# A change to a kernel

A Trainium2 kernel in Tile. Each change is traced through the code before it is run; then its result is given, and at the end why.

## The inputs

From the reference program:

~~~python
D_MODEL = 1024
BATCH = 1
SEQ = 4096
DEPTH = 1
CHUNK = 64
Q_BLOCK = 128
FOX_HEADS = 8
FOX_HEAD_DIM = 64
FOX_WIDTH = FOX_HEADS * FOX_HEAD_DIM
RET_HEADS = 4
RET_HEAD_DIM = 128
RET_WIDTH = RET_HEADS * RET_HEAD_DIM
D_MIX = FOX_WIDTH + RET_WIDTH
SPLIT_SIZES = [FOX_WIDTH, FOX_WIDTH, FOX_WIDTH, FOX_WIDTH, FOX_HEADS, RET_WIDTH, RET_WIDTH, RET_WIDTH, RET_WIDTH]
D_IN = sum(SPLIT_SIZES)
ROPE_BASE = 10000.0
NORM_EPS = 1e-6
GN_EPS = 1e-5
kernel_name = "hybrid_fox_retention_block"
_drawn_inputs = setup_inputs
def setup_inputs(seed: int = 0) -> dict:
    key = jax.random.key(seed)
    kx, kg1, kin, kfb, kout, kg2 = jax.random.split(key, 6)
    x = jax.random.normal(kx, (BATCH, SEQ, D_MODEL), jnp.float32)
    pre_norm_gain = 1.0 + 0.02 * jax.random.normal(kg1, (DEPTH, D_MODEL), jnp.float32)
    w_in = jax.random.normal(kin, (DEPTH, D_MODEL, D_IN), jnp.float32) * (D_MODEL ** -0.5)
    fox_forget_bias = jnp.linspace(1.0, 6.0, FOX_HEADS, dtype=jnp.float32)[None, :] + 0.01 * jax.random.normal(kfb, (DEPTH, FOX_HEADS), jnp.float32)
    w_out = jax.random.normal(kout, (DEPTH, D_MIX, D_MODEL), jnp.float32) * (D_MIX ** -0.5)
    post_norm_gain = 1.0 + 0.02 * jax.random.normal(kg2, (DEPTH, D_MODEL), jnp.float32)
    return {"x": x, "pre_norm_gain": pre_norm_gain, "w_in": w_in, "fox_forget_bias": fox_forget_bias, "w_out": w_out, "post_norm_gain": post_norm_gain}
def setup_inputs(seed=0):
    import zlib
    import numpy as np
    out = dict(_drawn_inputs(seed))
    spreads = {}
    factors = {}
    for name, (base, spread) in spreads.items():
        noise = np.random.default_rng([zlib.crc32(name.encode()), seed]).standard_normal(out[name].shape)
        drawn = base * np.exp(spread * noise) if base else spread * noise
        out[name] = __import__('jax').numpy.asarray(drawn.astype(out[name].dtype))
    for name, factor in factors.items():
        out[name] = (out[name] * factor).astype(out[name].dtype)
    return out
~~~

## The kernel

This version passes the check below.

~~~python
import math
from contextlib import ExitStack
import concourse.bass as bass
import concourse.tile as tile
from concourse import mybir
from concourse._compat import with_exitstack
F32 = mybir.dt.float32
F32R = mybir.dt.float32r
F16 = mybir.dt.float16
BF16 = mybir.dt.bfloat16
AF = mybir.ActivationFunctionType
ALU = mybir.AluOpType
AX = mybir.AxisListType
D = 1024
KT = 8
FH = 8
RH = 4
NEG = -1.0e30
NORM_EPS = 1e-6
GN_EPS = 1e-5
PSHIFT = 24.0
PASSES = ((0, 0), (0, 1), (1, 0))
COST_MM = 216.0
PLO_POOL = (1,)
@with_exitstack
def kernel_body(
    ctx: ExitStack,
    tc: tile.TileContext,
    x: bass.AP,
    pre_gain: bass.AP,
    w_in: bass.AP,
    fbias: bass.AP,
    w_out: bass.AP,
    post_gain: bass.AP,
    rope: bass.AP,
    cst: bass.AP,
    chunk_decay,
    out: bass.AP,
):
    nc = tc.nc
    S = x.shape[1]
    NT = S // 128
    NB = S // 512
    x2 = x[0]
    w2 = w_in[0]
    wo2 = w_out[0]
    out2 = out[0]
    KC = max(8, NB + 1)
    BUFS = dict(w=8, xt=8, kc=KC, vt=KC, s4=6, xq=4, lq=2, s2=8, z1=4, pf=2, ph=4, pl=4, sm=12, cc=2, st=4, pv=2, gen=2)
    sbp = ctx.enter_context(tc.tile_pool(name="sbp", bufs=1))
    psp = ctx.enter_context(tc.tile_pool(name="psp", bufs=1, space=bass.MemoryType.PSUM))
    drp = ctx.enter_context(tc.tile_pool(name="drp", bufs=1, space=bass.MemoryType.DRAM))
    cnt = [0]
    def SB(tag, shape, dt=F32):
        cnt[0] += 1
        return sbp.tile(shape, dt, tag=tag, name=f"{tag}_{cnt[0]}", bufs=BUFS.get(tag, 1))
    def PS(tag):
        cnt[0] += 1
        return psp.tile([128, 512], F32, tag=tag, name=f"{tag}_{cnt[0]}", bufs=BUFS[tag])
    def DR(name, shape, dt=F32):
        return drp.tile(shape, dt, tag=name, name=name)
    def f32(ap):
        return ap.bitcast(F32)
    def mm(o, lhsT, rhs, start, stop):
        nc.tensor.matmul(out=o, lhsT=lhsT, rhs=rhs, start=start, stop=stop, skip_group_check=True)
    def dma(o, i):
        nc.sync.dma_start(out=o, in_=i)
    chains = []
    def spawn(gen):
        if next(gen, None) is not None:
            chains.append(gen)
    def tick():
        for c in list(chains):
            if next(c, None) is None:
                chains.remove(c)
    done = set()
    def until(key):
        while key not in done:
            assert chains, key
            tick()
    def flush():
        while chains:
            tick()
    def tt(o, a, b, op):
        nc.vector.tensor_tensor(out=o, in0=a, in1=b, op=op)
    def ts(o, a, s1, s2, op0, op1):
        nc.vector.tensor_scalar(out=o, in0=a, scalar1=s1, scalar2=s2, op0=op0, op1=op1)
    def stt(o, a, s, b, op0, op1):
        nc.vector.scalar_tensor_tensor(out=o, in0=a, scalar=s, in1=b, op0=op0, op1=op1)
    XT = DR("XT", [NB, KT, 128, 2, 512])
    QL = [DR(f"QL{h}", [2, 64, S]) for h in range(FH)]
    KL = [DR(f"KL{h}", [2, 64, S]) for h in range(FH)]
    CK = DR("CK", [3, FH, S])
    ZO = DR("ZO", [3, 512])
    VD = [DR(f"VD{g}", [4, 128, NT, 129], F16) for g in range(2)]
    ZD = [DR(f"ZD{g}", [4, 128, NT, 64]) for g in range(2)]
    MX = [DR(f"MX{b}", [KT, 128, 4, 128]) for b in range(NB)]
    NC1 = 256 + RH * 128 + 2 * RH
    csb = SB("csb", [128, NC1])
    tri = csb[:, 0:128]
    idf = csb[:, 128:256]
    dpt = csb[:, 256 : 256 + RH * 128].rearrange("p (h i) -> p h i", h=RH)
    kdec = csb[:, 256 + RH * 128 : 256 + RH * 128 + RH]
    epsp = csb[:, 256 + RH * 128 + RH : NC1]
    idb = SB("idb", [128, 128], BF16)
    maskT = SB("maskT", [128, 128], BF16)
    maskM = SB("maskM", [128, 128], BF16)
    gain = SB("gain", [128, KT])
    fbb = SB("fbb", [128, FH])
    nhalf = SB("nhalf", [128, 4])
    vsc = [SB(f"vsc{g}", [128, 2]) for g in range(2)]
    state = [SB(f"state{h}", [128, 5, 128]) for h in range(2)]
    def setup():
        dma(gain, pre_gain[0].rearrange("(k p) -> p k", p=128))
        dma(csb, cst[:, 0:NC1])
    def setup2():
        dma(fbb, fbias[0:1, :].to_broadcast([128, FH]))
        nc.vector.memset(nhalf, -0.5)
        mk = SB("s2", [128, 2, 128])
        dma(mk, cst[:, NC1 : NC1 + 256].rearrange("p (a i) -> p a i", a=2))
        zo = SB("s2", [3, 512])
        nc.vector.memset(zo, 1.0)
        nc.vector.memset(zo[0:1], 0.0)
        dma(ZO, zo)
        on = SB("s2", [FH, 512])
        nc.vector.memset(on, 1.0)
        for b in range(NB):
            dma(CK[0, :, b * 512 : (b + 1) * 512], on)
        nc.vector.tensor_copy(out=idb, in_=idf)
        nc.vector.tensor_copy(out=maskT, in_=mk[:, 0, :])
        nc.vector.tensor_copy(out=maskM, in_=mk[:, 1, :])
    def w_raw(g, k):
        rows = slice(k * 128, (k + 1) * 128)
        raw = SB("s4", [128, 1024 + (FH if g == 0 else 0)])
        if g == 4:
            dma(raw, wo2[rows, :])
            return raw
        base = 0 if g < 2 else 2048 + FH
        src = w2[rows, base : base + 2048].rearrange("p (s c) -> p s c", s=4)[:, :, (g % 2) * 256 : (g % 2) * 256 + 256]
        if g == 0:
            dma(raw[:, 0:768].rearrange("p (s c) -> p s c", s=3), src[:, 0:3])
            dma(raw[:, 768:776], w2[rows, 2048 : 2048 + FH])
            dma(raw[:, 776:1032], src[:, 3])
        else:
            dma(raw.rearrange("p (s c) -> p s c", s=4), src)
        return raw
    def w_split(g, k, raw):
        wt = SB("w", [128, 2, 1024 + FH], F32R)
        n = raw.shape[1]
        hi, lo = wt[:, 0, 0:n], wt[:, 1, 0:n]
        if g == 4:
            nc.scalar.copy(out=hi, in_=raw)
            tt(lo, raw, f32(hi), ALU.subtract)
        else:
            gk = gain[:, k : k + 1]
            nc.scalar.activation(out=hi, in_=raw, func=AF.Copy, scale=gk)
            stt(lo, raw, gk, f32(hi), ALU.mult, ALU.subtract)
        return wt
    def v_scale(g, W):
        mk = SB("sm", [128, KT])
        for k in range(KT):
            nc.vector.tensor_reduce(out=mk[:, k : k + 1], in_=f32(W[k][:, 0, 512:768]), axis=AX.X, op=ALU.max, apply_absolute_value=True)
            if k + 1 < KT:
                yield 1
        m1 = SB("sm", [128, 1])
        nc.vector.tensor_reduce(out=m1, in_=mk, axis=AX.X, op=ALU.max)
        yield 1
        p = PS("gen")
        nc.tensor.transpose(p[0:1, 0:128], m1, idf)
        m2 = SB("sm", [1, 1])
        nc.vector.tensor_reduce(out=m2, in_=p[0:1, 0:128], axis=AX.X, op=ALU.max)
        yield 1
        ts(m2, m2, 1e-30, 1.0 / 32.0, ALU.max, ALU.mult)
        yield 1
        p2 = PS("gen")
        mm(p2[:, 0:1], tri[0:1, :], m2, True, True)
        yield 1
        nc.vector.tensor_copy(out=vsc[g][:, 1:2], in_=p2[:, 0:1])
        nc.vector.reciprocal(out=vsc[g][:, 0:1], in_=p2[:, 0:1])
        yield 1
        ts(vsc[g][:, 0:1], vsc[g][:, 0:1], 0.5, None, ALU.mult, ALU.bypass)
        done.add(("vsc", g))
    def a_load(b, n0, n1, tag="s4"):
        xs = []
        for t in range(n0, n1):
            xt_ = SB(tag, [128, D])
            dma(xt_, x2[b * 512 + t * 128 : b * 512 + (t + 1) * 128, :])
            xs.append(xt_)
        return xs
    def ptt(o, a, b, op):
        nc.gpsimd.tensor_tensor(out=o, in0=a, in1=b, op=op)
    def rstd_of(ss, n, scale, eps):
        v, r, a = (SB("sm", [128, 4])[:, 0:n] for _ in range(3))
        nc.gpsimd.tensor_scalar(out=v, in0=ss[:, 0:n], scalar1=scale, scalar2=eps, op0=ALU.mult, op1=ALU.add)
        ptt(r, v, nhalf[:, 0:n], ALU.pow)
        ptt(a, r, r, ALU.mult)
        ptt(a, a, v, ALU.mult)
        nc.gpsimd.tensor_scalar(out=a, in0=a, scalar1=-0.5, scalar2=1.5, op0=ALU.mult, op1=ALU.add)
        ptt(r, r, a, ALU.mult)
        return r
    def a_norm(xs, key):
        n = len(xs)
        ss = SB("sm", [128, 4])
        for t in range(n):
            junk = SB("s2", [128, D], BF16)
            nc.scalar.activation(out=junk, in_=xs[t], func=AF.Square, accum_out=ss[:, t : t + 1])
            yield 1
        r = rstd_of(ss, n, 1.0 / D, NORM_EPS)
        yield 1
        yield 1
        for t in range(n):
            ts(xs[t], xs[t], r[:, t : t + 1], None, ALU.mult, ALU.bypass)
            if t == n - 1:
                done.add(key)
            yield 1
    def split_bank(p, o):
        nc.scalar.copy(out=o[:, 0, :], in_=p)
        tt(o[:, 1, :], p, f32(o[:, 0, :]), ALU.subtract)
    def a_k(b, xs, t0, k, X):
        if t0 == 0:
            X.append(SB("kc" if b % 2 == 0 else "xt", [128, 2, 512], F32R))
        o = X[k]
        n = len(xs)
        until(("a", b, t0))
        p = PS("gen")
        for t in range(n):
            nc.tensor.transpose(p[:, t * 128 : (t + 1) * 128], xs[t][:, k * 128 : (k + 1) * 128], idf)
        sl = slice(t0 * 128, (t0 + n) * 128)
        nc.scalar.copy(out=o[:, 0, sl], in_=p[:, 0 : n * 128])
        yield 1
        tt(o[:, 1, sl], p[:, 0 : n * 128], f32(o[:, 0, sl]), ALU.subtract)
        if t0 + n == 4:
            done.add(("x", b, k))
            for _ in range(3):
                yield 1
            dma(XT[b, k], f32(o))
    def xt_load(b, k):
        o = SB("xt", [128, 2, 512], F32R)
        dma(f32(o), XT[b, k])
        return o
    def unit(outs, lhs, rhss):
        for k in range(KT):
            for i, (pw, px) in enumerate(PASSES):
                for o, r in zip(outs, rhss):
                    mm(o, lhs(k, pw, px), r(k, pw, px), k == 0 and i == 0, k == KT - 1 and i == 2)
            yield k
    def unit_T(W, X, col, p):
        return unit([p], lambda k, pw, px: W[k][:, pw, col : col + 128], [lambda k, pw, px: X[k][:, px, :]])
    def unit_N(W, X, t, cols, ps):
        return unit(
            ps,
            lambda k, pw, px: X[k][:, px, t * 128 : (t + 1) * 128],
            [lambda k, pw, px, c=c: W[k][:, pw, c[0] : c[1]] for c in cols],
        )
    def evac_qk(p, g, b, j):
        ih = 1 if j < 2 else 0
        if g == 0:
            hi, lo = SB("xq", [128, 512], F32R), SB("lq", [128, 512], F32R)
        else:
            st = SB("s4", [128, 2, 512], F32R)
            hi, lo = st[:, ih, :], st[:, 1 - ih, :]
        nc.scalar.copy(out=hi, in_=p)
        yield 1
        tt(lo, p, f32(hi), ALU.subtract)
        for _ in range(3):
            yield 1
        dst = QL if j < 2 else KL
        sl = slice(b * 512, (b + 1) * 512)
        for a in range(2):
            h = 4 * g + 2 * (j % 2) + a
            ps = slice(a * 64, (a + 1) * 64)
            if g == 0:
                dma(dst[h][ih, :, sl], f32(hi[ps]))
                dma(dst[h][1 - ih, :, sl], f32(lo[ps]))
            else:
                dma(dst[h][:, :, sl].rearrange("w p t -> p w t"), f32(st[ps]))
        stored.add((j, g, b))
    def fox_stage():
        vst = SB("s4", [128, 4, 4, 129], F16)
        nc.gpsimd.memset(vst[:, :, :, 64:65], 1.0)
        return vst, [None]
    def evac_vz(pv_, pz, g, b, t, vst, zst, pf_=None, ff=None):
        if t % 2 == 0:
            zst[0] = SB("s2", [128, 4, 2, 64])
        zs = zst[0]
        until(("vsc", g))
        f = vsc[g][:, 0:1]
        pvh = pv_.rearrange("p (h d) -> p h d", h=4)
        nc.scalar.activation(out=vst[:, :, t, 0:64], in_=pvh, func=AF.Copy, scale=f)
        th = SB("z1", [128, 256])
        nc.scalar.activation(out=th, in_=pz, func=AF.Tanh, scale=0.5)
        if pf_ is not None:
            tt(ff[:, t, :], pf_, fbb, ALU.add)
        yield 1
        stt(vst[:, :, t, 65:129], pvh, f, vst[:, :, t, 0:64], ALU.mult, ALU.subtract)
        stt(zs[:, :, t % 2, :], th.rearrange("p (h d) -> p h d", h=4), 1.0, pz.rearrange("p (h d) -> p h d", h=4), ALU.add, ALU.mult)
        for _ in range(3):
            yield 1
        if t % 2:
            dma(ZD[g][:, :, 4 * b + t - 1 : 4 * b + t + 1, :].rearrange("h p t d -> p h (t d)"), zs.rearrange("p h t d -> p h (t d)"))
        if t == 3:
            stored.add(("v", g, b))
            dma(VD[g][:, :, 4 * b : 4 * b + 4, :].rearrange("h p t d -> p h (t d)"), vst.rearrange("p h t d -> p h (t d)"))
    def forget_block(b, ff):
        n = 4 * FH
        f = ff.rearrange("p t h -> p (t h)")
        a = SB("sm", [128, n])
        e = SB("sm", [128, n])
        y = SB("sm", [128, n])
        q = SB("sm", [128, n])
        y2 = SB("sm", [128, n])
        yield 1
        yield 1
        stt(a, f, -1.0, f, ALU.mult, ALU.min)
        yield 1
        nc.scalar.activation(out=e, in_=a, func=AF.Exp)
        yield 1
        ts(y, e, 2.0, None, ALU.add, ALU.bypass)
        yield 1
        nc.vector.reciprocal(out=y, in_=y)
        yield 1
        tt(y, y, e, ALU.mult)
        yield 1
        tt(y2, y, y, ALU.mult)
        yield 1
        ts(q, y2, 1.0 / 17.0, None, ALU.mult, ALU.bypass)
        for c in (15.0, 13.0, 11.0, 9.0, 7.0, 5.0, 3.0):
            yield 1
            stt(q, q, 1.0 / c, y2, ALU.add, ALU.mult)
        yield 1
        stt(q, q, 1.0, y, ALU.add, ALU.mult)
        ts(a, f, 0.0, None, ALU.min, ALU.bypass)
        yield 1
        lf = SB("sm", [128, 4, FH])
        stt(lf.rearrange("p t h -> p (t h)"), q, -2.0, a, ALU.mult, ALU.add)
        yield 1
        yield 1
        p = PS("gen")
        for t in range(4):
            mm(p[0:FH, t * 128 : (t + 1) * 128], lf[:, t, :], tri, t == 0, t == 3)
        yield 1
        c = SB("s2", [FH, 512])
        carry = carries[-1]
        for t in range(4):
            sl = slice(t * 128, (t + 1) * 128)
            if t == 0 and carry is None:
                nc.vector.tensor_copy(out=c[:, sl], in_=p[0:FH, sl])
            else:
                prev = carry[:, 511:512] if t == 0 else c[:, t * 128 - 1 : t * 128]
                ts(c[:, sl], p[0:FH, sl], prev, None, ALU.add, ALU.bypass)
            yield 1
        carries.append(c)
        hi, lo = SB("s2", [FH, 512], F32R), SB("s2", [FH, 512], F32R)
        nc.scalar.activation(out=hi, in_=c, func=AF.Copy, scale=-8.0)
        yield 1
        stt(lo, c, -8.0, f32(hi), ALU.mult, ALU.subtract)
        for _ in range(3):
            yield 1
        dma(CK[1, :, b * 512 : (b + 1) * 512], f32(hi))
        dma(CK[2, :, b * 512 : (b + 1) * 512], f32(lo))
        stored.add(("c", b))
    carries = [None]
    stored = set()
    def phase_f0():
        setup()
        xs = a_load(0, 0, 4, "xt")
        raws = [w_raw(0, 0), w_raw(0, 1)]
        setup2()
        spawn(a_norm(xs, ("a", 0, 0)))
        flush()
        W = []
        X = []
        banks = [PS("st"), PS("st"), PS("st"), PS("st")]
        units = []
        vs = v_scale(0, W)
        for k in range(KT):
            W.append(w_split(0, k, raws[k]))
            if k + 2 < KT:
                raws.append(w_raw(0, k + 2))
            if k == KT - 2 and NB > 1:
                xa = a_load(1, 0, 2)
            spawn(a_k(0, xs, 0, k, X))
            tick()
            if k == 0:
                units = [unit_T(W, X, j * 128, banks[j]) for j in range(4)]
            until(("x", 0, k))
            for u in units:
                next(u)
            next(vs)
        chains.append(vs)
        for j in range(4):
            spawn(evac_qk(banks[j], 0, 0, j))
            tick()
        for b in range(NB):
            more = b + 1 < NB
            nX = []
            todo = []
            if more:
                if b:
                    xa = a_load(b + 1, 0, 2)
                xb = a_load(b + 1, 2, 4)
                todo = [(xa, 0, k) for k in range(KT)] + [(xb, 2, k) for k in range(KT)]
            ff = SB("sm", [128, 4, FH])
            ticks = [0 if b else 16]
            def f0_tick():
                ticks[0] += 1
                n = ticks[0]
                tick()
                if more:
                    if n == 9 or (b == 0 and n == 17):
                        spawn(a_norm(xa, ("a", b + 1, 0)))
                    if n == 18:
                        spawn(a_norm(xb, ("a", b + 1, 2)))
                    if n >= 28 and (n % 2 == 0 or b == 0) and todo:
                        xs, t0, k = todo.pop(0)
                        spawn(a_k(b + 1, xs, t0, k, nX))
            if b:
                for k in range(KT):
                    until(("x", b, k))
                for j in range(4):
                    p = PS("st")
                    for k in unit_T(W, X, j * 128, p):
                        f0_tick()
                    spawn(evac_qk(p, 0, b, j))
            vst, zst = fox_stage()
            if not more:
                flush()
                load_ready()
                for n in range(min(4, NB)):
                    load_x(n)
                for n in range(2):
                    load_lq(n)
            for t in range(4):
                pa = PS("st")
                pb = PS("pv")
                last = not more and t == 3
                for k in unit_N(W, X, t, ((512, 776), (776, 1032)), [pa[:, 0:264], pb[:, 0:256]]):
                    f0_tick()
                    if last:
                        f1.pre(k)
                spawn(evac_vz(pa[:, 0:256], pb[:, 0:256], 0, b, t, vst, zst, pa[:, 256:264], ff))
                if not more and t < 2:
                    for _ in max_tiles(t):
                        f0_tick()
            assert not todo
            spawn(forget_block(b, ff))
            X = nX
    class Group:
        def __init__(self, g):
            self.g = g
            self.W, self.X, self.raws = [], [], []
            self.done = 0
        def pre(self, k):
            self.raws.append(w_raw(self.g, k))
            if k >= 2:
                self.W.append(w_split(self.g, k - 2, self.raws[k - 2]))
            if self.g < 4:
                self.X.append(xt_load(0, k))
        def finish_pre(self):
            for k in (KT - 2, KT - 1):
                self.W.append(w_split(self.g, k, self.raws[k]))
    f1, r0, r1, og = Group(1), Group(2), Group(3), Group(4)
    nxt_group = {1: r0, 2: r1, 3: og}
    def group_blocks(G):
        X = G.X
        for b in range(NB):
            nX = []
            def hook(k, b=b, nX=nX):
                if b + 1 < NB:
                    nX.append(xt_load(b + 1, k))
                else:
                    nxt_group[G.g].pre(k)
            yield b, X, hook
            G.done = b + 1
            X = nX
    def fill_f1():
        G = f1
        G.finish_pre()
        W = G.W
        yield 20000.0
        for b, X, hook in group_blocks(G):
            for j in range(4):
                if b == 0 and j == 1:
                    spawn(v_scale(1, W))
                p = PS("gen")
                for k in unit_T(W, X, j * 128, p):
                    yield 3 * COST_MM
                spawn(evac_qk(p, 1, b, j))
            vst, zst = fox_stage()
            for t in range(4):
                p = PS("gen")
                for k in unit_N(W, X, t, ((512, 1024),), [p]):
                    if t == 3:
                        hook(k)
                    yield 3 * COST_MM
                spawn(evac_vz(p[:, 0:256], p[:, 256:512], 1, b, t, vst, zst))
    def rope_evac(p, rp, o, key):
        t2 = SB("s2", [128, 512])
        tt(o, p, rp[:, 0, :], ALU.mult)
        yield 1
        tt(t2[0:64], p[64:128], rp[0:64, 1, :], ALU.mult)
        yield 1
        tt(t2[64:128], p[0:64], rp[64:128, 1, :], ALU.mult)
        yield 1
        tt(o, o, t2, ALU.add)
        done.add(key)
    def group_norm(o, b, h, zz):
        o3 = o.rearrange("p (c i) -> p c i", c=4)
        mv = SB("sm", [128, 4, 2])
        bs = SB("sm", [128, 4, 6])
        yield 1
        for c in range(4):
            nc.vector.bn_stats(out=bs[:, c, :], in_=o3[:, c, :])
            if c % 2:
                yield 1
        for c in range(4):
            nc.vector.bn_aggr(out=mv[:, c, :], in_=bs[:, c, :])
        yield 1
        r = rstd_of(mv[:, :, 1], 4, 1.0, epsp[:, h : h + 1])
        for _ in range(3):
            yield 1
        for c in range(4):
            ts(o3[:, c, :], o3[:, c, :], mv[:, c, 0:1], r[:, c : c + 1], ALU.subtract, ALU.mult)
            if c % 2:
                yield 1
        stt(o3, o3, 0.5, zz, ALU.mult, ALU.mult)
        yield 1
        yield 1
        dma(MX[b][4 + h], o3)
    def retention(b, g, hh, qT, kT, vt, zt):
        h = 2 * (g - 2) + hh
        cd = chunk_decay[h]
        cs = [slice(c * 128, (c + 1) * 128) for c in range(4)]
        vh = slice(hh * 128, (hh + 1) * 128)
        until(("rope", g, b, hh))
        until(("rope", g, b, 2 + hh))
        pt = PS("gen")
        for c in range(4):
            nc.tensor.transpose(pt[:, cs[c]], kT[:, cs[c]], idf)
        yield 4 * 109
        kd = SB("s2", [128, 512])
        nc.scalar.activation(out=kd, in_=pt, func=AF.Copy, scale=kdec[:, h : h + 1])
        yield 0
        psc = PS("gen")
        for c in range(4):
            mm(psc[:, cs[c]], kT[:, cs[c]], qT[:, cs[c]], c == 0, c == 3)
        yield 4 * 218
        sT = SB("s2", [128, 512])
        tt(
            sT.rearrange("p (c i) -> p c i", c=4),
            psc.rearrange("p (c i) -> p c i", c=4),
            dpt[:, h : h + 1, :].to_broadcast([128, 4, 128]),
            ALU.mult,
        )
        yield 0
        pu = PS("gen")
        for c in range(4):
            mm(pu[:, cs[c]], kd[:, cs[c]], vt[:, c, vh], c == 0, c == 3)
        yield 4 * 218
        sa = state[hh]
        sl5 = [(4 * b + c) % 5 for c in range(5)]
        if b == 0:
            nc.vector.memset(sa[:, 0, :], 0.0)
        for c in range(4):
            stt(sa[:, sl5[c + 1], :], sa[:, sl5[c], :], cd, pu[:, cs[c]], ALU.mult, ALU.add)
        yield 0
        po = PS("gen")
        for c in range(4):
            mm(po[:, cs[c]], sT[:, cs[c]], vt[:, c, vh], c == 0, False)
            mm(po[:, cs[c]], qT[:, cs[c]], sa[:, sl5[c], :], False, c == 3)
        yield 8 * 218
        o = SB("s2", [128, 512])
        nc.scalar.copy(out=o, in_=po)
        spawn(group_norm(o, b, h, zt[:, :, vh]))
        yield 0
    def evac_r(p, t, vt, zt):
        nc.scalar.copy(out=vt[:, t, :], in_=p[:, 0:256])
        th = SB("z1", [128, 256])
        nc.scalar.activation(out=th, in_=p[:, 256:512], func=AF.Tanh, scale=0.5)
        yield 1
        stt(zt[:, t, :], th, 1.0, p[:, 256:512], ALU.add, ALU.mult)
    def fill_r(G):
        g = G.g
        G.finish_pre()
        W = G.W
        yield 10000.0
        rets = []
        fresh = [None]
        def pump(k):
            if k not in (3, 4, 6, 7) or (rets and rets[0] is fresh[0] and k < 6):
                return 0
            fresh[0] = None
            while rets:
                c = next(rets[0], None)
                if c is not None:
                    return c
                rets.pop(0)
            return 0
        for b, X, hook in group_blocks(G):
            vt = SB("s4", [128, 4, 256])
            zt = SB("s4", [128, 4, 256])
            for t in range(4):
                p = PS("gen")
                for k in unit_N(W, X, t, ((512, 1024),), [p]):
                    yield 3 * COST_MM + pump(k)
                spawn(evac_r(p, t, vt, zt))
                if t == 2:
                    rp = SB("s4", [128, 2, 512])
                    dma(rp, rope[b])
            for hh in range(2):
                qk = []
                for j in (hh, 2 + hh):
                    p = PS("gen")
                    for k in unit_T(W, X, j * 128, p):
                        if j == 3:
                            hook(k)
                        yield 3 * COST_MM + pump(k)
                    o = SB("s2", [128, 512])
                    spawn(rope_evac(p, rp, o, ("rope", g, b, j)))
                    qk.append(o)
                rets.append(retention(b, g, hh, qk[0], qk[1], vt, zt))
                fresh[0] = rets[-1]
        for _ in range(3):
            yield 1000.0
        while rets:
            yield 1000.0 + pump(6)
    items = [(h, qb) for h in range(FH) for qb in range(NB)]
    attn_done = {}
    chunks = {}
    chunk_list = [(h, c) for h in range(FH) for c in range(NB)]
    def is_stored(h, b):
        g = h // 4
        return all(x in stored for x in [("c", b), ("v", g, b)] + [(j, g, b) for j in range(4)])
    freed = [0]
    def load_ready():
        while cpos[0] < min(len(chunk_list), BUFS["kc"] + freed[0]) and is_stored(*chunk_list[cpos[0]]):
            load_chunk(*chunk_list[cpos[0]])
            cpos[0] += 1
    def get_chunk(h, c):
        while (h, c) not in chunks:
            if not is_stored(h, c):
                push(h)
            load_ready()
        return chunks[h, c]
    def load_chunk(h, c):
        kc = SB("kc", [128, 2, 512], F32R)
        sl = slice(c * 512, (c + 1) * 512)
        dma(f32(kc[:, 0, :]), KL[h].rearrange("w p t -> (w p) t")[:, sl])
        dma(f32(kc[0:3, 1, :]), CK[:, h, sl])
        dma(f32(kc[3:67, 1, :]), KL[h][0, :, sl])
        vt = SB("vt", [128, 4, 129], F16)
        dma(vt, VD[h // 4][h % 4, :, 4 * c : 4 * c + 4, :])
        chunks[h, c] = (kc, vt)
    xqs = {}
    lqs = {}
    def load_x(n):
        if n >= len(items):
            return
        h, qb = items[n]
        while not is_stored(h, qb):
            push(h)
        xq = SB("xq", [128, 512], F32R)
        sl = slice(qb * 512, (qb + 1) * 512)
        dma(f32(xq[0:3, :]), ZO)
        dma(f32(xq[3:67, :]), QL[h][1, :, sl])
        xqs[n] = xq
    def load_lq(n):
        if n >= len(items):
            return
        h, qb = items[n]
        lq = SB("lq", [128, 512], F32R)
        dma(f32(lq), QL[h].rearrange("w p t -> (w p) t")[:, qb * 512 : (qb + 1) * 512])
        z = SB("z1", [128, 4, 64])
        dma(z, ZD[h // 4][h % 4, :, 4 * qb : 4 * qb + 4, :])
        lqs[n] = (lq, z)
    def max_tiles(n):
        if n >= len(items):
            return
        h, qb = items[n]
        xq = xqs[n]
        mrow = SB("mrow", [128, 4, NB])
        for t in range(4):
            for c in range(qb + 1):
                kc, _ = get_chunk(h, c)
                diag = c == qb
                w = 128 * (t + 1) if diag else 512
                wm = max(w, 256)
                p = PS("st")
                mm(p[:, 0:wm], xq[0:67, t * 128 : (t + 1) * 128], kc[0:67, 1, 0:wm], True, not diag)
                if diag:
                    mm(p[:, w - 128 : w], idb, maskM, False, True)
                nc.vector.tensor_reduce(out=mrow[:, t, c : c + 1], in_=p[:, 0:w], axis=AX.X, op=ALU.max)
                yield 1
        spawn(max_row(n, xq, mrow, qb))
    def max_row(n, xq, mrow, qb):
        m4 = SB("sm", [128, 4])
        nc.vector.tensor_reduce(out=m4, in_=mrow[:, :, 0 : qb + 1], axis=AX.X, op=ALU.max, negate=True)
        for _ in range(5):
            yield 1
        p = PS("st")
        for t in range(4):
            nc.tensor.transpose(p[0:1, t * 128 : (t + 1) * 128], m4[:, t : t + 1], idf)
        yield 1
        ts(xq[0:1, :], p[0:1, :], PSHIFT, None, ALU.add, ALU.bypass)
        done.add(("m", n))
    def drain(gen):
        for _ in gen:
            pass
    cpos = [0]
    def attention():
        load_ready()
        for n in range(4):
            if n not in xqs:
                load_x(n)
        pvq = []
        LAG = 3
        def plo(kt):
            return nc.gpsimd.tensor_tensor if PLO_POOL[kt % len(PLO_POOL)] else nc.vector.tensor_tensor
        def emit_pv():
            it, kt, i, ph, pl, first, last = pvq.pop(0)
            h, qb = items[it["n"]]
            _, vt = chunks_use[it["n"], kt]
            if first:
                it["acc"] = [PS("pv"), PS("pv")]
            for t in range(max(0, i), 4):
                a = it["acc"][t // 2]
                o = (t % 2) * 256
                sl = slice(t * 128, (t + 1) * 128)
                v = vt[:, kt % 4, :]
                if first and t % 2 == 0:
                    mm(a[:, o : o + 129], ph[:, sl], v, True, False)
                    mm(a[:, o : o + 65], pl[:, sl], v[:, 0:65], False, i == t)
                else:
                    mm(a[:, o : o + 65], pl[:, sl], v[:, 0:65], False, False)
                    mm(a[:, o : o + 129], ph[:, sl], v, False, i == t)
            if qb == NB - 1 and kt % 4 == 3:
                freed[0] += 1
            load_ready()
            if i == 1 or last:
                b = 0 if i == 1 else 1
                if b == 0:
                    it["ac"] = SB("s2", [128, 4, 129])
                nc.scalar.copy(
                    out=it["ac"][:, 2 * b : 2 * b + 2, :],
                    in_=it["acc"][b].rearrange("p (t d) -> p t d", t=2)[:, :, 0:129],
                )
            if last:
                spawn(finish_item(it))
        def finish_item(it):
            h, qb = items[it["n"]]
            ac = it["ac"]
            z = it["z"]
            rec = SB("sm", [128, 4, 1])
            o = ac[:, :, 0:64]
            yield 1
            nc.vector.reciprocal(out=rec, in_=ac[:, :, 64:65])
            tt(o, o, ac[:, :, 65:129], ALU.add)
            yield 1
            ts(rec, rec, vsc[h // 4][:, 1:2], None, ALU.mult, ALU.bypass)
            tt(o, o, z, ALU.mult)
            yield 1
            tt(o, o, rec.to_broadcast([128, 4, 64]), ALU.mult)
            for _ in range(3):
                yield 1
            dma(MX[qb][h // 2][:, :, (h % 2) * 64 : (h % 2) * 64 + 64], o)
            attn_done[h, qb] = True
        chunks_use = {}
        for n, (h, qb) in enumerate(items):
            xq = xqs.pop(n)
            lq, z = lqs.pop(n)
            it = dict(n=n, z=z)
            until(("m", n))
            mg = max_tiles(n + 2)
            nm = 4 * (items[n + 2][1] + 1) + 1 if n + 2 < len(items) else 0
            steps = 4 * (qb + 1)
            em = 0
            for kt in range(steps):
                c, kk = kt // 4, kt % 4
                kc, vt = get_chunk(h, c)
                chunks_use[n, kt] = (kc, vt)
                i = kt - 4 * qb
                q0 = max(0, i) * 128
                qm = min(q0, 256)
                st = PS("st")
                mm(st[:, qm:512], kc[0:67, 1, kk * 128 : (kk + 1) * 128], xq[0:67, qm:512], True, False)
                mm(st[:, qm:512], kc[:, 0, kk * 128 : (kk + 1) * 128], lq[:, qm:512], False, i < 0)
                if i >= 0:
                    mm(st[:, q0 : q0 + 128], idb, maskT, False, True)
                pf = SB("pf", [128, 512])
                ph = SB("ph", [128, 512], F16)
                pl = SB("pl", [128, 512], F16)
                nc.scalar.activation(out=pf[:, q0:512], in_=st[:, q0:512], func=AF.Exp, scale=0.125)
                nc.scalar.activation(out=ph[:, q0:512], in_=st[:, q0:512], func=AF.Exp, scale=0.125)
                plo(kt)(out=pl[:, q0:512], in0=pf[:, q0:512], in1=ph[:, q0:512], op=ALU.subtract)
                pvq.append((it, kt, i, ph, pl, kt == 0, kt == steps - 1))
                tgt = (nm * (kt + 1)) // steps
                cost = 2 * (512 - qm) * 0.42 + (56 if i >= 0 else 0)
                while em < tgt:
                    em += 1
                    cost += 216 * (next(mg, None) or 0)
                if kt % 2 and len(pvq) > LAG:
                    for _ in range(2):
                        cost += 88 * (4 - max(0, pvq[0][2]))
                        emit_pv()
                yield cost
            drain(mg)
            load_x(n + 4)
            load_lq(n + 2)
        while pvq:
            emit_pv()
    def fill_o():
        G = og
        G.finish_pre()
        W = G.W
        gb = SB("s4", [128, D])
        dma(gb, post_gain[0:1, :].to_broadcast([128, D]))
        yield 10000.0
        banks = [0]
        def bank():
            banks[0] += 1
            return PS("gen" if attn_alive[0] else ("gen", "st", "st")[banks[0] % 3])
        def load_mx(n):
            mxt = SB("s4", [128, KT, 128])
            dma(mxt, MX[n // 4][:, :, n % 4, :].rearrange("e p d -> p e d"))
            mxs[n] = mxt
        def ready(n):
            return all((h, n // 4) in attn_done for h in range(FH))
        def fetch(n):
            while len(mxs) < 2 and mpos[0] < NT and mpos[0] <= n and ready(mpos[0]):
                load_mx(mpos[0])
                mpos[0] += 1
        mxs = {}
        mpos = [0]
        def prep(n):
            mxt = mxs.pop(n)
            X = []
            for half in range(2):
                p = bank()
                for e in range(4):
                    nc.tensor.transpose(p[:, e * 128 : (e + 1) * 128], mxt[:, half * 4 + e, :], idf)
                o = SB("xt", [128, 2, 512], F32R)
                split_bank(p, o)
                X += [o[:, :, e * 128 : (e + 1) * 128] for e in range(4)]
                yield 440
            Xs[n] = X
        def o_half(p, y, ss, hf, gb):
            junk = SB("s2", [128, 512], BF16)
            nc.scalar.activation(out=junk, in_=p, func=AF.Square, accum_out=ss[:, hf : hf + 1])
            tt(y[:, hf * 512 : (hf + 1) * 512], p, gb[:, hf * 512 : (hf + 1) * 512], ALU.mult)
            yield 1
        def o_final(y, ss, xr, r0_):
            yield 1
            ptt(ss[:, 2:3], ss[:, 0:1], ss[:, 1:2], ALU.add)
            r = rstd_of(ss[:, 2:3], 1, 1.0 / D, NORM_EPS)
            for _ in range(3):
                yield 1
            stt(y, y, r[:, 0:1], xr, ALU.mult, ALU.add)
            yield 1
            dma(out2[r0_ : r0_ + 128, :], y)
        Xs = {}
        for n in range(NT):
            if n not in Xs:
                while not ready(n):
                    yield -1
                flush()
                fetch(n)
                yield 4000.0
                yield from prep(n)
            r0_ = n * 128
            tag = "s4" if attn_alive[0] else "kc"
            xr = SB(tag, [128, D])
            dma(xr, x2[r0_ : r0_ + 128, :])
            y = SB(tag, [128, D])
            ss = SB("sm", [128, 4])
            X = Xs.pop(n)
            nxt = None
            for hf in range(2):
                p = bank()
                fetch(n + 2)
                if hf == 1 and n + 1 in mxs:
                    nxt = prep(n + 1)
                for k in unit(
                    [p],
                    lambda k, pw, px: X[k][:, px, :],
                    [lambda k, pw, px: W[k][:, pw, hf * 512 : (hf + 1) * 512]],
                ):
                    yield 3 * COST_MM
                    if nxt is not None and k in (1, 4):
                        yield next(nxt)
                spawn(o_half(p, y, ss, hf, gb))
            if nxt is not None:
                next(nxt, None)
            spawn(o_final(y, ss, xr, r0_))
        flush()
    attn_alive = [True]
    def fillers():
        yield from fill_f1()
        yield from fill_r(r0)
        yield from fill_r(r1)
        yield from fill_o()
    fg = fillers()
    alive = [True]
    def step_fill():
        try:
            tick()
            return next(fg)
        except StopIteration:
            alive[0] = False
            return -1
    def push(h):
        if h < 4 or not alive[0]:
            tick()
        else:
            step_fill()
    with tc.manual_schedule():
        phase_f0()
        RATIO = 1.18
        credit = 0.0
        for c in attention():
            tick()
            credit = min(credit + c * RATIO, 4000.0)
            while credit > 0 and alive[0]:
                u = step_fill()
                if u < 0:
                    break
                credit -= u
        attn_alive[0] = False
        flush()
        while alive[0]:
            if step_fill() < 0 and alive[0]:
                raise RuntimeError("the filler is blocked")
def _constants(S):
    import numpy as np
    half = 64
    f = np.float32
    inv = (f(1.0) / (f(10000.0) ** (np.arange(half, dtype=f) / f(half)))).astype(f)
    ang = (np.arange(S, dtype=f)[:, None] * inv[None, :]).astype(f)
    cos = np.cos(ang.astype(np.float64)).astype(f).T
    sin = np.sin(ang.astype(np.float64)).astype(f).T
    tab = np.stack([np.concatenate([cos, cos], 0), np.concatenate([-sin, sin], 0)], 0)
    rope = np.ascontiguousarray(tab.reshape(2, 128, S // 512, 512).transpose(2, 1, 0, 3))
    lg = np.log1p(-np.exp(np.linspace(math.log(1.0 / 32), math.log(1.0 / 512), RH)))
    dk = 128.0 ** -0.5
    i = np.arange(128)
    ii, jj = i[None, :], i[:, None]
    tri = (jj <= ii).astype(f)
    mT = np.where(jj > ii, f(NEG), f(0.0)).astype(f)
    parts = [tri, np.eye(128, dtype=f)]
    for h in range(RH):
        same = (ii // 64) == (jj // 64)
        earlier = (jj // 64) < (ii // 64)
        dist = np.where(same, np.abs(ii - jj), ii - jj)
        d = np.where(same | earlier, np.exp(lg[h] * dist), 0.0)
        parts.append((d * np.exp(-lg[h] * (ii + 1.0)) * dk).astype(f))
    parts.append(np.stack([np.exp(lg[h] * (127.0 - i)) * dk for h in range(RH)], 1).astype(f))
    parts.append(np.stack([GN_EPS * np.exp(-2.0 * lg[h] * (i + 1.0)) for h in range(RH)], 1).astype(f))
    parts += [mT, np.ascontiguousarray(mT.T)]
    cst = np.ascontiguousarray(np.concatenate(parts, 1))
    return rope, cst, [float(np.exp(lg[h] * 128.0)) for h in range(RH)]
_INS = ["x", "pre_norm_gain", "w_in", "fox_forget_bias", "w_out", "post_norm_gain"]
def kernel(**inputs):
    import numpy as _np
    import concourse.bacc as _bacc
    import concourse.tile as _tile
    from concourse import mybir as _mybir
    from concourse.bass_utils import run_bass_kernel_spmd as _run
    nc = _bacc.Bacc("TRN2", target_bir_lowering=False, num_devices=1, dynamic_dma_scratch_size=1024)
    arrays, args = {}, []
    shape = inputs["x"].shape
    rope, cst, decay = _constants(shape[1])
    named = [(n, inputs[n]) for n in _INS] + [("rope", rope), ("cst", cst)]
    for name, a in named:
        a = _np.ascontiguousarray(a)
        arrays[f"in_{name}_dram"] = a
        args.append(nc.dram_tensor(f"in_{name}_dram", a.shape, _mybir.dt.from_np(a.dtype), kind="ExternalInput").ap())
    out = nc.dram_tensor("out_0_dram", shape, _mybir.dt.from_np(_np.dtype("float32")), kind="ExternalOutput").ap()
    with _tile.TileContext(nc) as tc:
        kernel_body(tc, *args, decay, out)
    r = _run(nc, [arrays], core_ids=[0])
    return r.results[0]["out_0_dram"]
~~~

## The check

Each version is built for the chip and then run in the instruction-level simulator with its race detector on. The run must end, and the outputs must be finite and agree with the reference within bounds. A version can fail by a data race, a semaphore race, a deadlock, NaN or inf, wrong values, a read of memory that it has not written, or a refusal by the build. The simulator fills memory that was never written with NaN and refuses most reads of bytes that still belong to an earlier tile. Tile gives a tile its slot at its first write; tiles of one tag take their slots in the order in which the code first writes them, while other ready work may be reordered; a deadlock over slots is found when the kernel is built.

## Change 1, to the kernel above

~~~diff
--- before.py
+++ after.py
@@ -255,7 +255,8 @@
     def evac_qk(p, g, b, j):
         ih = 1 if j < 2 else 0
         if g == 0:
-            hi, lo = SB("xq", [128, 512], F32R), SB("lq", [128, 512], F32R)
+            tags = ("xq", "lq") if b + 1 < NB else ("s2", "s2")
+            hi, lo = (SB(tag, [128, 512], F32R) for tag in tags)
         else:
             st = SB("s4", [128, 2, 512], F32R)
             hi, lo = st[:, ih, :], st[:, 1 - ih, :]
@@ -417,19 +418,18 @@
             if b:
                 for k in range(KT):
                     until(("x", b, k))
+                if not more and NB > 4:
+                    for n in range(4):
+                        load_x(n)
+                    load_ready()
+                    for n in range(2):
+                        load_lq(n)
                 for j in range(4):
                     p = PS("st")
                     for k in unit_T(W, X, j * 128, p):
                         f0_tick()
                     spawn(evac_qk(p, 0, b, j))
             vst, zst = fox_stage()
-            if not more:
-                flush()
-                load_ready()
-                for n in range(min(4, NB)):
-                    load_x(n)
-                for n in range(2):
-                    load_lq(n)
             for t in range(4):
                 pa = PS("st")
                 pb = PS("pv")
@@ -439,7 +439,7 @@
                     if last:
                         f1.pre(k)
                 spawn(evac_vz(pa[:, 0:256], pb[:, 0:256], 0, b, t, vst, zst, pa[:, 256:264], ff))
-                if not more and t < 2:
+                if not more and t < 2 and NB > 4:
                     for _ in max_tiles(t):
                         f0_tick()
             assert not todo
@@ -448,17 +448,30 @@
     class Group:
         def __init__(self, g):
             self.g = g
-            self.W, self.X, self.raws = [], [], []
-            self.done = 0
+            self.W, self.X = [], []
+            self.released = 0
         def pre(self, k):
-            self.raws.append(w_raw(self.g, k))
-            if k >= 2:
-                self.W.append(w_split(self.g, k - 2, self.raws[k - 2]))
+            if k == 0:
+                spawn(self.load())
+            self.released = k + 1
             if self.g < 4:
                 self.X.append(xt_load(0, k))
-        def finish_pre(self):
-            for k in (KT - 2, KT - 1):
-                self.W.append(w_split(self.g, k, self.raws[k]))
+        def load(self):
+            raws = [w_raw(self.g, k) for k in range(AHEAD)]
+            for _ in range(4):
+                yield 1
+            for k in range(KT):
+                while self.released <= k:
+                    yield 1
+                self.W.append(w_split(self.g, k, raws[k]))
+                if k + AHEAD < KT:
+                    raws.append(w_raw(self.g, k + AHEAD))
+                yield 1
+                yield 1
+        def wait(self):
+            while len(self.W) < KT:
+                yield 1500.0
+    AHEAD = 3
     f1, r0, r1, og = Group(1), Group(2), Group(3), Group(4)
     nxt_group = {1: r0, 2: r1, 3: og}
     def group_blocks(G):
@@ -471,13 +484,11 @@
                 else:
                     nxt_group[G.g].pre(k)
             yield b, X, hook
-            G.done = b + 1
             X = nX
     def fill_f1():
         G = f1
-        G.finish_pre()
+        yield from G.wait()
         W = G.W
-        yield 20000.0
         for b, X, hook in group_blocks(G):
             for j in range(4):
                 if b == 0 and j == 1:
@@ -581,9 +592,8 @@
         stt(zt[:, t, :], th, 1.0, p[:, 256:512], ALU.add, ALU.mult)
     def fill_r(G):
         g = G.g
-        G.finish_pre()
+        yield from G.wait()
         W = G.W
-        yield 10000.0
         rets = []
         fresh = [None]
         def pump(k):
@@ -712,6 +722,10 @@
         for n in range(4):
             if n not in xqs:
                 load_x(n)
+        if NB <= 4:
+            for n in range(2):
+                load_lq(n)
+                drain(max_tiles(n))
         pvq = []
         LAG = 3
         def plo(kt):
@@ -810,7 +824,7 @@
             emit_pv()
     def fill_o():
         G = og
-        G.finish_pre()
+        yield from G.wait()
         W = G.W
         gb = SB("s4", [128, D])
         dma(gb, post_gain[0:1, :].to_broadcast([128, D]))
~~~

### Trace

**Step 1. Inventory.**
- `evac_qk`: for g == 0 in the last block, hi and lo move from tags xq/lq to s2. Shape and dtype are unchanged.
- `phase_f0`: `load_x`, `load_ready` and `load_lq` move ahead of the last block's `unit_T` loop. The `flush()` goes. Tags xq, kc, vt, lq, z1.
- `max_tiles` gains `NB > 4`.
- `Group`: loading becomes a chain `load()` gated by `released`, with AHEAD = 3. `finish_pre` becomes `wait()`. Tags s4, w.
- `fill_f1`, `fill_r`, `fill_o`: wait instead of `finish_pre`; two fixed yields go.
- `attention`: a branch for NB <= 4.

**Step 2. Sizes and names.** S = 4096, NB = 8, NT = 32, KC = 9. The NB <= 4 branch is dead and the moved loads run at b = 7. `AHEAD` is assigned in `kernel_body` before `phase_f0()` is called. The generator expression yields exactly two tiles to unpack. A [128, 512] F32R tile has 2048 bytes; s2 already holds [128, 4, 129] F32, 2064 bytes, so no tag grows.

**Step 3. Are the moved loads reading stored data without the flush?** `load_x` takes items 0 to 3, (0,0) to (0,3), and spins on `while not is_stored(h, qb): push(h)`. Key ("c", b) comes about 29 ticks after `forget_block(b)` is spawned, and a block has 64 ticks, so c0 to c5 are present. The Q, K, c and v keys are added in the same chain step as their DMAs, so later reads of QL, KL, CK, VD and ZD trace behind those writes, and Tile orders them. `load_ready` stops at chunk 6, since `forget_block(6)` is just spawned: cpos = 6. Chunks 6 and 7 come later through `get_chunk`, which ticks until stored. `max_tiles(0)` and `max_tiles(1)` need only chunks 0 and 1.

**Step 4. Slots for these loads.** xq has 4 slots. The last users are the pairs of block 6, whose DMAs are five or so ticks after spawn, and 32 `unit_N` ticks followed. So four `load_x` tiles fit, and block 7 no longer asks for xq or lq. Had it still used xq, it would have waited on tiles held into attention; `tags = ("xq", "lq") if b + 1 < NB else ("s2", "s2")` avoids that. For kc, block 6's X holds 8 of 9 slots, and its last matmuls are already emitted; block 7's X is in xt. The six chunk loads wait only on earlier instructions.

**Step 5. z1.** Two z tiles take slots before attention. `evac_vz(6, t=3)` has written th but its `stt` is still pending in a chain. Slots: 4, with that th plus two z's, three live. The next th in block 7 comes after 40 ticks, when the old th is free. Two slots then serve the th's, as in the earlier order.

**Step 6. s2 with 8 slots.** Block 7's pairs live about 5 ticks of each 8-tick unit, so one pair is live at a time. Worst time, ticks 24 to 29: the pair of j = 2, c5 or c6, hi and lo of `forget_block(6)`, perhaps zs. That is at most 6 or 7. After `unit_T`, j = 3's pair meets zs and c6 only. No exhaustion.

**Step 7. sm and PSUM without the flush.** `forget_block(6)` ends near tick 29, inside the 32 `unit_T` ticks, before ff7's first write at tick 40. Its gen bank is one of two, with no other gen user there. Tag st has 4: the bank of j = 3 is read by `tt` one tick into the next unit, while pa takes another slot. PSUM banks of live tiles stay distinct.

**Step 8. Does `load()` overwrite W too soon, or ask for a w slot that never frees?** `pre(k)` runs after `unit` yields k, so the last matmuls with old W[k] are emitted: t = 3 in f0 and f1, hh = 1 with j = 3 in `fill_r`. `while self.released <= k: yield 1` holds `w_split(k)` until then. At k = 0 one old tile is free, at k = 7 all eight. ScalarE's write waits on already emitted TensorE work, so no cycle.

**Step 9. s4 with 6 slots.** `load` takes three raws at once; after `w_split(k)` frees raw k, raw k + 3 takes its place: never over 3. In f0 and f1, vst adds one. In `fill_r` at b = 7, hh = 1, j = 3, k = 0: vt7, zt7, rp7 and three raws make 6 exactly. Are vt6 and zt6 gone? Retention (6, hh = 0) gets 6 of its 8 yields during hh = 1; it ends in unit t = 0 of block 7. Retention (6, hh = 1) then ends around t = 2, k = 4; its `group_norm` chain needs about 11 ticks, and t = 3 plus three more units give 32. They are released. Six fits. `fill_r` for the next group starts allocating vt only after `wait()`, when all raws are split.

**Step 10. Can the gated chain spin forever?** `flush()` loops while chains exist, so a flush between `pre(0)` and `pre(7)` would never end. The removed flush stood before `f1.pre`. The flush in `fill_o` comes after `wait()`. The one after attention matters: where is the filler then? Attention cost per head is about 59k + 31k + 46k, for 8 heads 1.09M, times 1.18 gives 1.29M credit. Fill up to the end of r1 is roughly 331k + 2 × 394k plus waits, about 1.16M. So og's eight `pre` calls are past with more than 100k to spare, and the flush terminates. The spins in `until` wait for keys of other chains.

**Step 11. `wait()` and list contents.** It yields 1500.0, positive, so neither the credit loop breaks nor `the filler is blocked` is raised; each `step_fill` ticks the load chain. `G.X` is filled by all eight `pre` calls before the group starts, as `group_blocks` reads it first. `v_scale(1, W)` sees eight tiles after the wait. The deleted `done` and `raws` attributes have no readers left in the printed code.

**Step 12. Weighing.** No store, load or slot order was found broken. The riskiest access is the three early raws in `fill_r`, filling s4 to exactly six; it is closed by retention of block 6 ending by t = 2. The second is the flush after attention, closed by the margin of step 10. The forecast is a pass, with leftover doubt on slot counts.

Verdict before the run: it passes the check (chance of passing: 82 in 100).

### Result

The version passed the check.

## Why change 1 passed

A near version deadlocked:

~~~text
DeadlockException: Deadlock detected!
Tile xq_627_4137 (needed by I-4139, InstTensorCopy from kernel.py::262) is waiting for a slot of tag 'xq' of pool 'sbp' (bufs=4); all of that tag's slots are held by xq_606_4045, xq_607_4048, xq_608_4051, xq_609_4054.
If the tiles on a line above must be live at the same time, raise bufs= for their tag or give some of them another tag.
  line 990, in kernel: with _tile.TileContext(nc) as tc:
~~~

From that version to this one:

~~~diff
--- before.py
+++ after.py
@@ -256,5 +256,6 @@
         ih = 1 if j < 2 else 0
         if g == 0:
-            hi, lo = SB("xq", [128, 512], F32R), SB("lq", [128, 512], F32R)
+            tags = ("xq", "lq") if b + 1 < NB else ("s2", "s2")
+            hi, lo = (SB(tag, [128, 512], F32R) for tag in tags)
         else:
             st = SB("s4", [128, 2, 512], F32R)
~~~

The place that could most easily have broken is tag xq, which has `xq=4` slots. At the last block the change runs `load_x(n)` for four items before the `unit_T` loop. Those four tiles stay live into attention, which reads them long after block 7's `evac_qk` has been emitted.

The near version differs only in `evac_qk`, which still took `SB("xq", ...)` there. Its message shows a fifth xq tile waiting while xq_606 to xq_609 hold all four slots. Their consecutive numbers mark the four `load_x` tiles, since `evac_qk` takes an lq tile after each xq tile, and by the hunk's line numbers line 262 is `nc.scalar.copy(out=hi, in_=p)`. The holders' last readers come later in the code, and `tc.manual_schedule()` keeps each engine in its written order, so no slot can free. That rule, a slot held until its tile's last use, shows in the message and the code.

Here `tags = ("xq", "lq") if b + 1 < NB else ("s2", "s2")` sends the last block's pair to s2. That tag has 8 slots, and the pair's DMAs follow four ticks after its spawn. The two `load_lq` tiles likewise fill `lq=2`, so moving xq alone would likely have stalled on lq (not run). In the earlier kernel, block 7's `evac_qk` calls and a `flush()` came before the loads, which protected the old tags.

On a chip. No chip run of this version is shown, and a pass in the simulator leaves that open.

The trace in hindsight. The forecast was right, and by the real cause. Step 4 decided it: it said that block 7 on xq "would have waited on tiles held into attention", which is the near version's message.

Step 3 is false in "Chunks 6 and 7 come later through `get_chunk`". Chunk 6 is loaded by the `load_ready()` that opens `attention()`, because `forget_block(6)` has ended during block 7's 64 unit ticks. Chunk 7 follows from the `load_ready()` in `emit_pv`, once `forget_block(7)` has stored its key and before `max_tiles(7)` asks for the chunk. The order stays safe.

The counts of steps 6, 9 and 10 recompute: eight s2 slots suffice, three raws plus vt7, zt7 and rp7 make six, and 1.29M credit stands against about 1.16M of fill. The pass settles the doubts on slot counts and on the flush after attention for this size; the NB <= 4 branch was not run.

To carry over. When loads that stay live into a later phase are moved ahead of a producer sharing their tag, count the slots those loads hold and check that each later first write of that tag, and of its companion tag, still finds one.
